# Deeper ring for the gathered down-projection rows: five slots, 45 rows per trip, and a new order of gathers, dot products and Pool subtractions

A Trainium2 kernel in raw Bass, reviewed for correctness before it was run.

## The reference

~~~python
import jax, jax.numpy as jnp
from jax import lax
import numpy as np
D_MODEL = 1024
BATCH = 1
SEQ = 512
DEPTH = 1
EPS = 1e-6
NEG_INF = -1e30
N_ATTN_HEADS = 8
ATTN_HEAD_DIM = 64
ATTN_V_DIM = 2 * ATTN_HEAD_DIM
QK_WIDTH = N_ATTN_HEADS * 2 * ATTN_HEAD_DIM
ATTN_WIDTH = N_ATTN_HEADS * ATTN_V_DIM
ROT_DIM = ATTN_HEAD_DIM // 4
ROPE_THETA = 500000.0
Q_BLOCK = 128
POOL_WINDOWS = (2, 4, 8, 16)
N_POOL_GROUPS = len(POOL_WINDOWS)
POOL_WIDTH = D_MODEL
POOL_GROUP_DIM = POOL_WIDTH // N_POOL_GROUPS
IN_WIDTH = 2 * QK_WIDTH + ATTN_WIDTH + POOL_WIDTH
N_BRANCHES = 2
N_MOD = 6
PEER_HEADS = 8
N_KEYS = 128
N_EXPERTS = N_KEYS * N_KEYS
PEER_QUERY_DIM = 256
PEER_HALF = PEER_QUERY_DIM // 2
PEER_TOPK = 16
PEER_TOKEN_BLOCK = 128
kernel_name = "hybrid_pool_diffattn_peer_block"
def rms_norm(x, gain):
    xf = x.astype(jnp.float32)
    y = xf * lax.rsqrt(jnp.mean(xf * xf, axis=-1, keepdims=True) + EPS)
    return (y * gain.astype(jnp.float32)).astype(x.dtype)
def rope_partial(t, cos, sin):
    half = ROT_DIM // 2
    c = cos[:, :, None, None, :]
    s = sin[:, :, None, None, :]
    t1 = t[..., :half].astype(jnp.float32)
    t2 = t[..., half:ROT_DIM].astype(jnp.float32)
    rot = jnp.concatenate([t1 * c - t2 * s, t2 * c + t1 * s], axis=-1).astype(t.dtype)
    return jnp.concatenate([rot, t[..., ROT_DIM:]], axis=-1)
def causal_multiscale_pool(xp):
    S = xp.shape[1]
    xf = xp.astype(jnp.float32)
    cs = jnp.cumsum(xf, axis=1)
    t = jnp.arange(S)
    outs = []
    for g, w in enumerate(POOL_WINDOWS):
        csg = cs[:, :, g]
        lag = jnp.pad(csg, ((0, 0), (w, 0), (0, 0)))[:, :S]
        cnt = jnp.minimum(t + 1, w).astype(jnp.float32)[None, :, None]
        outs.append((csg - lag) / cnt - xf[:, :, g])
    return jnp.stack(outs, axis=2).astype(xp.dtype)
def diff_attention(q, k, v, lam):
    S = q.shape[1]
    scale = ATTN_HEAD_DIM ** -0.5
    outs = []
    for i in range(S // Q_BLOCK):
        lo, hi = i * Q_BLOCK, (i + 1) * Q_BLOCK
        qb, kb, vb = q[:, lo:hi], k[:, :hi], v[:, :hi]
        s = jnp.einsum('bqhcd,bkhcd->bhcqk', qb, kb).astype(jnp.float32) * scale
        mask = (lo + jnp.arange(Q_BLOCK))[:, None] >= jnp.arange(hi)[None, :]
        p = jax.nn.softmax(jnp.where(mask, s, NEG_INF), axis=-1)
        a = p[:, :, 0] - lam * p[:, :, 1]
        outs.append(jnp.einsum('bhqk,bkhd->bqhd', a.astype(vb.dtype), vb))
    return jnp.concatenate(outs, axis=1)
def _peer_block(hb, ib, gb, down, up):
    u = down[ib]
    pre = jnp.einsum('td,thkd->thk', hb, u).astype(jnp.float32)
    w = (gb * jax.nn.gelu(pre, approximate=False)).astype(hb.dtype)
    return jnp.einsum('thk,thkd->td', w, up[ib])
def peer(h, w_query, sub_keys, down, up):
    B, S, D = h.shape
    T = B * S
    hf = h.reshape(T, D)
    q = (hf @ w_query).reshape(T, PEER_HEADS, 2, PEER_HALF)
    s = jnp.einsum('thpd,pkd->thpk', q, sub_keys).astype(jnp.float32)
    sv, si = lax.top_k(s, PEER_TOPK)
    cand = (sv[:, :, 0, :, None] + sv[:, :, 1, None, :]).reshape(T, PEER_HEADS, PEER_TOPK * PEER_TOPK)
    cand_idx = (si[:, :, 0, :, None] * N_KEYS + si[:, :, 1, None, :]).reshape(T, PEER_HEADS, PEER_TOPK * PEER_TOPK)
    top_s, top_pos = lax.top_k(cand, PEER_TOPK)
    idx = jnp.take_along_axis(cand_idx, top_pos, axis=-1)
    g = jax.nn.softmax(top_s, axis=-1)
    nb = T // PEER_TOKEN_BLOCK
    out = lax.map(
        lambda a: _peer_block(a[0], a[1], a[2], down, up),
        (hf.reshape(nb, PEER_TOKEN_BLOCK, D),
         idx.reshape(nb, PEER_TOKEN_BLOCK, PEER_HEADS, PEER_TOPK),
         g.reshape(nb, PEER_TOKEN_BLOCK, PEER_HEADS, PEER_TOPK)))
    return out.reshape(B, S, D)
def setup_inputs(seed: int = 0) -> dict:
    key = jax.random.key(seed)
    ks = jax.random.split(key, 26)
    f32 = jnp.float32
    D, L = D_MODEL, DEPTH
    def nrm(k, shape, scale):
        return jax.random.normal(k, shape, f32) * scale
    return {
        'x': nrm(ks[0], (BATCH, SEQ, D), 1.0),
        'c': nrm(ks[1], (BATCH, D), 1.0),
        'positions': jax.random.randint(ks[2], (BATCH, 1), 0, 4096, jnp.int32) + jnp.arange(SEQ, dtype=jnp.int32)[None, :],
        'norm_mix_gain': 1.0 + nrm(ks[3], (L, D), 0.05),
        'norm_ffn_gain': 1.0 + nrm(ks[4], (L, D), 0.05),
        'w_ada': nrm(ks[5], (L, D, N_MOD * D), D ** -0.5),
        'b_ada': nrm(ks[6], (L, N_MOD * D), 0.02),
        'w_in': nrm(ks[7], (L, D, IN_WIDTH), D ** -0.5),
        'w_gate': nrm(ks[8], (L, D, N_BRANCHES * D), D ** -0.5),
        'b_gate': nrm(ks[9], (L, N_BRANCHES * D), 0.02),
        'pool_w': nrm(ks[10], (L, N_POOL_GROUPS, POOL_GROUP_DIM, POOL_GROUP_DIM), POOL_GROUP_DIM ** -0.5),
        'pool_scale': 1.0 + nrm(ks[11], (L, POOL_WIDTH), 0.1),
        'lambda_q1': nrm(ks[12], (L, ATTN_HEAD_DIM), 0.1),
        'lambda_k1': nrm(ks[13], (L, ATTN_HEAD_DIM), 0.1),
        'lambda_q2': nrm(ks[14], (L, ATTN_HEAD_DIM), 0.1),
        'lambda_k2': nrm(ks[15], (L, ATTN_HEAD_DIM), 0.1),
        'attn_subln_gain': 1.0 + nrm(ks[16], (L, ATTN_WIDTH), 0.05),
        'w_branch_pool': nrm(ks[17], (L, POOL_WIDTH, D), POOL_WIDTH ** -0.5),
        'w_branch_attn': nrm(ks[18], (L, ATTN_WIDTH, D), ATTN_WIDTH ** -0.5),
        'w_out': nrm(ks[19], (L, D, D), D ** -0.5),
        'peer_w_query': nrm(ks[20], (L, D, PEER_HEADS * PEER_QUERY_DIM), D ** -0.5),
        'peer_sub_keys': nrm(ks[21], (L, 2, N_KEYS, PEER_HALF), PEER_HALF ** -0.5),
        'peer_down': nrm(ks[22], (L, N_EXPERTS, D), D ** -0.5),
        'peer_up': nrm(ks[23], (L, N_EXPERTS, D), 0.3),
        'final_norm_gain': 1.0 + nrm(ks[24], (D,), 0.05),
    }
def reference(x, c, positions, norm_mix_gain, norm_ffn_gain, w_ada, b_ada, w_in, w_gate, b_gate,
              pool_w, pool_scale, lambda_q1, lambda_k1, lambda_q2, lambda_k2, attn_subln_gain,
              w_branch_pool, w_branch_attn, w_out, peer_w_query, peer_sub_keys, peer_down, peer_up,
              final_norm_gain):
    B, S, D = x.shape
    inv_freq = ROPE_THETA ** (-jnp.arange(0, ROT_DIM, 2, dtype=jnp.float32) / ROT_DIM)
    ang = positions.astype(jnp.float32)[..., None] * inv_freq
    cos, sin = jnp.cos(ang), jnp.sin(ang)
    c_act = jax.nn.silu(c)
    for l in range(DEPTH):
        mod = (c_act @ w_ada[l] + b_ada[l]).reshape(B, N_MOD, D)
        shift_m, scale_m, gate_m, shift_f, scale_f, gate_f = [mod[:, i, None, :] for i in range(N_MOD)]
        h = rms_norm(x, norm_mix_gain[l]) * (1.0 + scale_m) + shift_m
        proj = h @ w_in[l]
        q, k, v, xp = jnp.split(proj, [QK_WIDTH, 2 * QK_WIDTH, 2 * QK_WIDTH + ATTN_WIDTH], axis=-1)
        pooled = causal_multiscale_pool(xp.reshape(B, S, N_POOL_GROUPS, POOL_GROUP_DIM))
        ya = jnp.einsum('bsgc,gcd->bsgd', pooled, pool_w[l]).reshape(B, S, POOL_WIDTH) * pool_scale[l]
        y_pool = ya @ w_branch_pool[l]
        lam_init = 0.8 - 0.6 * float(np.exp(-0.3 * l))
        lam = (jnp.exp(jnp.sum(lambda_q1[l] * lambda_k1[l]).astype(jnp.float32))
               - jnp.exp(jnp.sum(lambda_q2[l] * lambda_k2[l]).astype(jnp.float32)) + lam_init)
        qh = rope_partial(q.reshape(B, S, N_ATTN_HEADS, 2, ATTN_HEAD_DIM), cos, sin)
        kh = rope_partial(k.reshape(B, S, N_ATTN_HEADS, 2, ATTN_HEAD_DIM), cos, sin)
        vh = v.reshape(B, S, N_ATTN_HEADS, ATTN_V_DIM)
        o = diff_attention(qh, kh, vh, lam)
        o = rms_norm(o, attn_subln_gain[l].reshape(N_ATTN_HEADS, ATTN_V_DIM)) * (1.0 - lam_init)
        y_attn = o.reshape(B, S, ATTN_WIDTH) @ w_branch_attn[l]
        gates = jax.nn.sigmoid(h @ w_gate[l] + b_gate[l]).reshape(B, S, N_BRANCHES, D)
        merged = gates[:, :, 0] * y_pool + gates[:, :, 1] * y_attn
        x = x + gate_m * (merged @ w_out[l])
        h2 = rms_norm(x, norm_ffn_gain[l]) * (1.0 + scale_f) + shift_f
        x = x + gate_f * peer(h2, peer_w_query[l], peer_sub_keys[l], peer_down[l], peer_up[l])
    return rms_norm(x, final_norm_gain)
_drawn_inputs = setup_inputs
def setup_inputs(seed=0):
    import zlib
    import numpy as np
    out = dict(_drawn_inputs(seed))
    spreads = {}
    factors = {'b_gate': 8.0,
     'lambda_q1': 3.389,
     'lambda_q2': 8.0,
     'lambda_k2': 3.013,
     'attn_subln_gain': 3.405,
     'norm_ffn_gain': 3.048}
    for name, (base, spread) in spreads.items():
        noise = np.random.default_rng([zlib.crc32(name.encode()), seed]).standard_normal(out[name].shape)
        drawn = base * np.exp(spread * noise) if base else spread * noise
        out[name] = __import__('jax').numpy.asarray(drawn.astype(out[name].dtype))
    for name, factor in factors.items():
        out[name] = (out[name] * factor).astype(out[name].dtype)
    return out
~~~

## The kernel before

This version passed the check below.

Parts that the change does not touch are left out, as marked.

~~~python
import concourse.bass as bass
from concourse import mybir
from contextlib import ExitStack
import numpy as np
P = 128
D = 1024
S = 512
KT = D // P
TB = S // P
CH = 256
HEADS = 8
HD = 64
ROT = 16
WINDOWS = (2, 4, 8, 16)
PADW = 16
NKEYS = 128
PH = 8
TOPK = 16
EPS = 1e-6
LAM_INIT = 0.8 - 0.6 * float(np.exp(-0.3 * 0))
DTB = 3
DT = DTB * P
ET = 128
UN = 16
BT = 8
GC = 16
GG = 8
DN0 = 20
DNA = 16
DNB = 20
DN = DNA + DNB
DR = 3
EXP_AT = 11
ROWS = 44
NEG = -3.0e38
MASKED = -1.0e30
MAGIC = 12582912.0
TWO_PI = (6.28125, 0.0019350051879882812, 3.0199157663446332e-07)
PI_BELOW = 3.1415925
C_ID, C_ROT, C_MASK, C_FREQ, C_INV, C_IOTA = 0, 128, 256, 384, 385, 401
C_W = 401 + 128
K_C, K_BADA, K_BGATE, K_PSCALE, K_GMIX, K_GFFN, K_SUBLN = 0, 8, 56, 72, 80, 88, 96
K_W = 104
STAGES = (("xp", 4), ("gateA", 4), ("pool", 1), ("branchP", 4), ("gateB", 4), ("q", 4), ("k", 4),
          ("v", 4), ("branchA", 4), ("out", 4), ("query", 8))
def chunk_plan():
    return [(s, c) for s, n in STAGES for c in range(n)]
CHUNKS = chunk_plan()
FIRST = {s: CHUNKS.index((s, 0)) for s, _ in STAGES}
def stream_plan():
    order = [("ada", j, r) for j in range(2) for r in range(4)]
    late = [("ada", j, r) for j in range(2, 6) for r in range(4)]
    for n in range(len(CHUNKS)):
        order.append(("w", n))
        if n >= FIRST["pool"] - 3 and late:
            order.append(late.pop(0))
    return order
STREAM = stream_plan()
AT = {item: n for n, item in enumerate(STREAM)}
RAW_SLOTS = 3
def after_batch(b):
    first = DNA + b + b // 4
    return [first] + ([first + 1] if b % 4 == 3 else [])
def rows_of_batch(b):
    return list(range(2 * b, 2 * b + 2)) if b < 4 else list(range(3 * b - 4, 3 * b - 1))
def tile_plan():
    tiles = []
    for s, c in CHUNKS:
        if s == "pool":
            tiles += [(s, n, "dve") for n in range(8)]
        elif s == "v":
            tiles += [(s, c * TB + tb, "act") for tb in range(TB)]
        else:
            who = "dve" if s in ("branchP", "branchA", "out") else "act"
            tiles += [(s, 2 * c + n, who) for n in range(2)]
    tiles += [("score", n, "act") for n in range(16)]
    tiles += [("h2tok", n, "dve") for n in range(2)]
    tiles += [("x1tok", n, "act") for n in range(8)]
    tiles += [("gaterow", n, "dve") for n in range(2)]
    return tiles
TILES = tile_plan()
TILE_AT = {(k, i): n for n, (k, i, _) in enumerate(TILES)}
def emptied(kind, index):
    n = TILE_AT[kind, index]
    who = TILES[n][2]
    return who, sum(1 for t in TILES[:n + 1] if t[2] == who)
def layer(nc, consts, chans, rows, xT_d, pos_d, subk_d, ada_d, wdram, downT, down, up, gmat, ged, x1d, gated, out):
    f32, f32r = mybir.dt.float32, mybir.dt.float32r
    i32, u32 = mybir.dt.int32, mybir.dt.uint32
    ALU, ACT, AX = mybir.AluOpType, mybir.ActivationFunctionType, mybir.AxisListType
    with ExitStack() as ctx:
        def sem(name):
            return ctx.enter_context(nc.semaphore(name))
        region = ctx.enter_context(nc.sbuf_tensor("region_base", [P, 1], f32))
        base = 64
        taken = [0]
        def place(name, shape, dt, kb):
            lead = int(kb * 1024) - base
            with ExitStack() as tmp:
                if lead > 0:
                    tmp.enter_context(nc.sbuf_tensor(name + "_lead", [P, lead // 4], f32))
                t = tmp.enter_context(nc.sbuf_tensor(name, shape, dt))
            return t
        low = [0.25]
        def small(name, shape, dt=f32):
# ... lines 106 to 108 left out
            assert low[0] <= 12, low[0]
            return t
        cst = small("cst", [P, C_W])
        chan = small("chan", [P, K_W])
# ... lines 113 to 162 left out
        rms1 = place("rms1", [P, S], f32, 205)
        prob = place("prob", [P, 2, 2, S], f32, 68)
        comb = place("comb", [P, 2, S], f32, 76)
        combT = place("combT", [P, 2, S], f32, 80)
        rms_o = place("rms_o", [P, 2, S], f32, 68)
        sqo = place("sqo", [P, HEADS, S], f32, 84)
        tmpo = place("tmpo", [P, KT, S], f32, 132)
        x1T = place("x1T", [P, KT, S], f32, 132)
        h2T = place("h2T", [P, KT, S], f32, 148)
        q2T = place("q2T", [P, 2 * PH, S], f32, 68)
        s_all = place("s_all", [P, TB, 2 * PH, NKEYS], f32, 12)
        oh_eq = place("oh_eq", [P, 2, 2, BT, P], f32r, 60)
        gstage = place("gstage", [P, 2, ET, GC], f32, 44)
        ohI_hi = place("ohI_hi", [P, 2, BT, P], f32r, 76)
        ohI_lo = place("ohI_lo", [P, 2, BT, P], f32r, 84)
        s_cur = place("s_cur", [P, 2 * PH, NKEYS], f32, 132)
        s_left = place("s_left", [P, 2 * PH, NKEYS], f32, 140)
        cand_left = place("cand_left", [P, PH, TOPK * TOPK], f32, 140)
        onehot = place("onehot", [P, PH, TOPK, TOPK], f32, 140)
        dot_junk = place("dot_junk", [P, D], f32, 140)
        cand = place("cand", [P, PH, TOPK, TOPK], f32, 148)
        draw = place("draw", [P, DR, D], f32, 156)
        dhi = place("dhi", [P, DR, KT, P], f32r, 168)
        dlo = [place(f"dlo{n}", [P, KT, P], f32r, kb) for n, kb in enumerate((92, 96, 185))]
        d_ring = place("d_ring", [P, 2, D], f32, 36)
        x1stage = place("x1stage", [P, TB, D], f32, 164)
        uraw = place("uraw", [P, 4, D], f32, 20)
        uhi = place("uhi", [P, 4, D], f32r, 44)
        ulo = place("ulo", [P, 4, D], f32r, 60)
        gein = place("gein", [P, 4, DT], f32, 76)
        wf = place("wf", [P, 2, DT], f32, 82)
        w_hi = place("w_hi", [P, 4, DT], f32r, 85)
        w_lo = place("w_lo", [P, 4, DT], f32r, 91)
        gtile = place("gtile", [P, 2, DT // GC, GG * GC], f32, 100)
        zeros = place("zeros", [P, S], f32r, 124)
        gain_row = place("gain_row", [P, D], f32, 128)
        u_ring = place("u_ring", [P, 8, D], f32, 148)
        yrow = place("yrow", [P, TB, D], f32, 132)
        x1tok = place("x1tok", [P, TB, D], f32, 164)
        bias_row = place("bias_row", [P, D], f32, 132)
        at = [181.0]
        def scratch(name, shape, dt=f32):
            t = place(name, shape, dt, at[0])
            at[0] += ((int(np.prod(shape[1:])) * 4 + 63) // 64) * 64 / 1024
            assert at[0] <= 207, at
            return t
        h2row = scratch("h2row", [P, D])
        gate_row = scratch("gate_row", [P, D])
        idx3 = scratch("idx3", [P, P + UN], i32)
        assert 3 * ROWS <= P + UN
        share3 = scratch("share3", [P, P])
        picked = scratch("picked", [P, 3, P])
# ... lines 215 to 230 left out
        at = [204.5]
        pre3 = scratch("pre3", [P, 3 * ROWS])
        pre_s = scratch("pre_s", [P, ROWS])
        idxd = scratch("idxd", [P, ROWS], i32)
        gel3 = scratch("gel3", [P, P])
        wexp = scratch("wexp", [P, P])
# ... lines 237 to 241 left out
        bank = ctx.enter_context(nc.psum_tensor("bank", [P, 8, S], f32))
# ... lines 243 to 286 left out
        exp_done = sem("exp_done")
        picked_ready = sem("picked_ready")
        pickT_ready = sem("pickT_ready")
        pickTs_ready = sem("pickTs_ready")
# ... lines 291 to 294 left out
        g_stored = [sem(f"g_stored{n}") for n in range(2)]
        idx_ready = sem("idx_ready")
        draw_in = [sem(f"draw_in{n}") for n in range(DR)]
        uraw_in = [sem(f"uraw_in{n}") for n in range(4)]
        dhi_ready = sem("dhi_ready")
        dlo_ready = sem("dlo_ready")
        pre_done = sem("pre_done")
        ge_ready = sem("ge_ready")
        ge_stored = [sem(f"ge_stored{n}") for n in range(2)]
        ge_in = [sem(f"ge_in{n}") for n in range(4)]
        uhi_ready = sem("uhi_ready")
        ulo_ready = sem("ulo_ready")
        g_in = [sem(f"g_in{n}") for n in range(2)]
        g_free = sem("g_free")
        up_done = sem("up_done")
        wf_ready = sem("wf_ready")
        whi_ready = sem("whi_ready")
        wlo_ready = sem("wlo_ready")
        zeros_ready = sem("zeros_ready")
        psum_done = sem("psum_done")
        idxd_ready = sem("idxd_ready")
        idxc_ready = sem("idxc_ready")
        pool_step = sem("pool_step")
        dve_step = sem("dve_step")
        d_in = [sem(f"d_in{n}") for n in range(2)]
        u_in = [sem(f"u_in{n}") for n in range(8)]
        dot_done = sem("dot_done")
        sum_done = sem("sum_done")
        pre3_ready = sem("pre3_ready")
        gel3_ready = sem("gel3_ready")
        rows_free = sem("rows_free")
        x1b_in = sem("x1b_in")
        y_ready = sem("y_ready")
        ss_ready = sem("ss_ready")
        out_ready = sem("out_ready")
        out_stored = sem("out_stored")
        block = ctx.enter_context(nc.Block())
        def wait_emptied(eng, kind, index):
            who, n = emptied(kind, index)
            eng.wait_ge(act_emptied if who == "act" else dve_emptied, n)
        def raw_arrived(eng, n):
            eng.wait_ge(raw_in[n % RAW_SLOTS], 16 * (n // RAW_SLOTS + 1))
        def raw_w(n):
            return raw[:, AT["w", n] % RAW_SLOTS, :].rearrange("p (k n) -> p k n", k=KT)
        N_OP = dict(norm1=0, pooled=8, ya=16, o=24, merged=32, norm2=40)
        N_MEAN = dict(norm1=0, o=1, norm2=1 + HEADS)
        UNITS = [(h, qb) for h in range(HEADS) for qb in range(TB)]
        @block.sync
        def _(sp):
            sp.dma_start(cst[:, :], consts).then_inc(const_in, 16)
            sp.dma_start(chan[:, :], chans).then_inc(const_in, 16)
            sp.dma_start(xT[:, :, :], xT_d).then_inc(xT_in, 16)
            for n, item in enumerate(STREAM):
                if n >= RAW_SLOTS:
                    sp.wait_ge(raw_free, n - RAW_SLOTS + 1)
                if item[0] == "ada":
                    src = ada_d[item[1], item[2]]
                else:
                    src = wdram[CHUNKS[item[1]][0]][CHUNKS[item[1]][1]]
                sp.dma_start(raw[:, n % RAW_SLOTS, :], src).then_inc(raw_in[n % RAW_SLOTS], 16)
# ... lines 355 to 368 left out
            def load_down(i, j):
                sp.wait_ge(dlo_ready, i + 1)
                sp.dma_start(draw[:, (j + 1) % DR, :], downT[bass.ds(i, 1)].rearrange("a p n -> (a p) n"))\
                  .then_inc(draw_in[(j + 1) % DR], 16)
            for i in range(DN0):
# ... lines 374 to 381 left out
            def load_up(i, slot):
                sp.wait_ge(ulo_ready, i + 1)
                sp.dma_start(uraw[:, slot, :], up[bass.ds(i * P, P), :]).then_inc(uraw_in[slot], 16)
            for n in range(2):
                sp.wait_ge(ge_stored[n], 16 * ET // 2)
# ... lines 387 to 390 left out
            with sp.Fori(0, ET // UN) as it:
                for e in range(UN):
                    if e % GG == 0:
                        half = e // GG
                        sp.wait_ge(g_free, 2 * it + half + 1)
                        sp.dma_start(gtile[:, half],
                                     gmat[:, :, bass.ds(it * UN + e, GG), :]
                                     .rearrange("c p i t -> p c (i t)")).then_inc(g_in[half], 16)
                    sp.wait_ge(wf_ready, it * UN + e + 1)
                    sp.dma_start(gein[:, e % 4, :],
                                 ged[bass.ds(it * UN + e, 1)].rearrange("a p n -> (a p) n"))\
                      .then_inc(ge_in[e % 4], 16)
                    load_up(it * UN + e, e % 4)
# ... lines 404 to 415 left out
        def _(pe):
            def mm3(dst, lhi, llo, rhi, rlo, first, last):
                pe.matmul(dst, lhi, rhi, start=first, stop=False)
                pe.matmul(dst, lhi, rlo, start=False, stop=False)
                return pe.matmul(dst, llo, rhi, start=False, stop=last)
            def free_bank(t):
                if t >= 4:
# ... lines 423 to 452 left out
            def attention():
                def scores(u):
                    h, qb = UNITS[u]
                    par, n = u % 2, (qb + 1) * P
                    if u >= 2:
                        pe.wait_ge(prob_ready, 2 * (u - 1))
                    else:
                        wait_emptied(pe, "v", 4 * TB - 1)
                    for c in range(2):
# ... lines 462 to 465 left out
                def values(u):
                    h, qb = UNITS[u]
                    pe.wait_ge(trs_ready, u + 1)
                    if qb == 0 and h >= 2:
                        pe.wait_ge(o_ready, h - 1)
                    for kb in range(qb + 1):
                        last = pe.matmul(bank[:, 6 + h % 2, qb * P:(qb + 1) * P],
                                         v_t[:, kb, h * P:(h + 1) * P],
                                         combT[:, u % 2, kb * P:(kb + 1) * P],
                                         start=(kb == 0), stop=(kb == qb))
                    last.then_inc(pv_ready, 1)
                pe.wait_ge(rot_used, 2 * HEADS)
                scores(0)
                scores(1)
                for u, (h, qb) in enumerate(UNITS):
                    pe.wait_ge(comb_ready, u + 1)
                    if u >= 2:
                        pe.wait_ge(trs_ready, u - 1)
                    for kb in range(qb + 1):
                        last = pe.transpose(bank[:, 4 + u % 2, kb * P:(kb + 1) * P],
                                            comb[:, u % 2, kb * P:(kb + 1) * P], ident)
                    last.then_inc(tr_ready, 1)
                    if u + 2 < len(UNITS):
# ... lines 489 to 498 left out
            t = 0
            for n, (stage, c) in enumerate(CHUNKS):
                if n in ada_before:
                    ada_columns(ada_before[n])
# ... lines 503 to 527 left out
                elif stage == "v":
                    for tb in range(TB):
# ... lines 530 to 535 left out
                        t += 1
                else:
                    for m in range(2):
                        free_bank(t)
# ... lines 540 to 561 left out
            pe.wait_ge(h2_ready, 8)
            for src, tiles in ((h2T, [6, 7]), (x1T, list(range(8)))):
                for n in tiles:
                    tb, half = n // 2, n % 2
# ... lines 566 to 588 left out
            with pe.Fori(0, DTB) as tb:
                for j in range(DNA):
                    down_products(tb * DN + DN0 + j, DN0 + j)
                pe.wait_ge(picked_ready, tb + 1)
                for n in range(3):
                    last = pe.transpose(bank[:, 4, n * P:(n + 1) * P], picked[:, n, :], ident)
# ... lines 595 to 631 left out
        def _(act):
# ... lines 633 to 776 left out
            act.sem_inc(ge_ready, 2)
            def down_hi(j, tb=None):
                slot, use = (j + 1) % DR, (j + DR) // DR if (j + 1) % DR else (j + 1) // DR
                act.wait_ge(draw_in[slot], 16 * use if tb is None else tb * (16 * DN // DR) + 16 * use)
                act.activation(dhi[:, slot].rearrange("p a b -> p (a b)"), draw[:, slot, :], ACT.Copy)\
                   .then_inc(dhi_ready, 1)
            def down_tile(i, j, tb=None):
                act.wait_ge(pre_done, i + 1)
                if j >= 2:
                    act.wait_ge(ge_stored[j % 2], 16 * (j // 2) if tb is None
                                else tb * (16 * DN // 2) + 16 * (j // 2))
                act.activation(ge[:, j % 2, :], bank[:, 6 + j % 2, 0:DT], ACT.Gelu)\
# ... lines 789 to 851 left out
        def _(dve):
# ... lines 853 to 900 left out
            def inverse_root(n, dst=rms1[:, :]):
                dve.wait_ge(root_ready, n + 1)
                dve.reciprocal(dst, dst)
                dve.drain()
            def lo_part(dst, src, hi, count, scalar=None, op=ALU.add):
                dve.wait_ge(ahi_ready, count)
                if scalar is None:
                    ins = dve.tensor_tensor(dst, src, hi.bitcast(f32), ALU.subtract)
                else:
                    ins = dve.scalar_tensor_tensor(dst, src, scalar, hi.bitcast(f32), op, ALU.subtract)
                return ins.then_inc(alo_ready, 1)
            dve.memset(ones[:, :], 1.0)
            dve.memset(eps_t[:, :], EPS)
# ... lines 914 to 925 left out
            for k in range(KT):
                dve.scalar_tensor_tensor(tmp1[:, k, :], xT[:, k, :], scaleA[:, k:k + 1], rms1[:, :],
                                         ALU.mult, ALU.mult).then_inc(part_ready, 1)
            dve.sem_inc(root_used, 1)
            follow(0)
            for k in range(KT):
# ... lines 932 to 935 left out
            dve.drain()
            dve.sem_inc(pads, 1)
            dve.wait_ge(pos_in, 48)
            ang, turns = rope_w[:, 0, :], rope_w[:, 1, :]
            dve.tensor_copy(turns, pos_i[:, :])
            dve.drain()
            dve.tensor_scalar(ang, turns, cst[:, C_FREQ:C_FREQ + 1], None, ALU.mult)
            dve.drain()
            for n, shift in ((0, 0.0), (1, 0.25)):
                arg = rope_w[:, 2 + n, :]
                dve.tensor_scalar(turns, ang, 1.0 / (2 * np.pi), shift, ALU.mult, ALU.add)
                dve.drain()
                dve.tensor_scalar(turns, turns, MAGIC, None, ALU.add)
                dve.drain()
                dve.tensor_scalar(turns, turns, -MAGIC, None, ALU.add)
                dve.drain()
                dve.scalar_tensor_tensor(arg, turns, -TWO_PI[0], ang, ALU.mult, ALU.add)
# ... lines 953 to 956 left out
                if n:
                    dve.tensor_scalar(arg, arg, np.pi / 2, None, ALU.add)
                    dve.drain()
                dve.tensor_scalar(arg, arg, PI_BELOW, -PI_BELOW, ALU.min, ALU.max).then_inc(sin_arg, 1)
                dve.drain()
            for n in range(2):
# ... lines 963 to 965 left out
                dve.drain()
            dve.sem_inc(lam_arg, 1)
            dve.wait_ge(lam_exp, 1)
            dve.tensor_tensor(neglam[:, :], lamt[:, 3:4], lamt[:, 2:3], ALU.subtract)
            dve.drain()
            dve.tensor_scalar(neglam[:, :], neglam[:, :], -LAM_INIT, None, ALU.add)
            def pooling(i):
                w = WINDOWS[i // 2]
# ... lines 974 to 993 left out
            def attention():
                def maxima(u):
# ... lines 996 to 1003 left out
                    dve.drain()
                    dve.tensor_scalar(att_bias[:, par, :], att_max[:, par, :], -(HD ** -0.5), None, ALU.mult)\
                       .then_inc(max_ready, 1)
                maxima(0)
                maxima(1)
                for u, (h, qb) in enumerate(UNITS):
                    par, n = u % 2, (qb + 1) * P
                    dve.wait_ge(prob_ready, 2 * (u + 1))
# ... lines 1012 to 1017 left out
                    dve.tensor_scalar(comb[:, par, 0:n], prob[:, par, 1, 0:n], att_neg[:, par:par + 1],
                                      None, ALU.mult)
                    dve.drain()
                    dve.scalar_tensor_tensor(comb[:, par, 0:n], prob[:, par, 0, 0:n],
# ... lines 1022 to 1025 left out
                for h in range(HEADS):
# ... lines 1027 to 1030 left out
                    dve.drain()
                    dve.sem_inc(root_used, 1)
                    dve.tensor_scalar(tmpo[:, h, :], tmpo[:, h, :], 1.0 - LAM_INIT, None, ALU.mult)\
                       .then_inc(part_ready, 1)
                    dve.drain()
                    lo_part(r1_lo[:, h, :], tmpo[:, h, :], r1_hi[:, h, :], 24 + h + 1)
            for n, (stage, c) in enumerate(CHUNKS):
                if n + 1 < len(CHUNKS):
                    follow(n + 1)
# ... lines 1040 to 1044 left out
                elif stage == "pool":
                    for i in range(8):
# ... lines 1047 to 1049 left out
                        dve.drain()
                        dve.sem_inc(dve_emptied, 1)
                elif stage == "branchP":
                    for m in range(2):
# ... lines 1054 to 1058 left out
                elif stage in ("q", "k") or (stage == "v" and c == 0):
                    done = 2 * (n - FIRST["q"])
                    for r in range(max(0, done - 2), done):
                        dve.wait_ge(rot_ready, r + 1)
                        if r == 0:
                            dve.wait_ge(sin_done, 2)
                        dst = (qT if r < HEADS else kT)[:, r % HEADS, :]
                        dve.tensor_tensor(q_tmp[:, 0, :], q_raw[:, r % 2, :], rope_cos[:, :], ALU.mult)
                        dve.tensor_tensor(q_tmp[:, 1, :], bank[:, 4 + r % 2, :], rope_sin[:, :], ALU.mult)
# ... lines 1068 to 1082 left out
                elif stage == "out":
                    if c == 0:
                        dve.wait_ge(xR_in, 16)
                    for m in range(2):
# ... lines 1087 to 1097 left out
                        if i == KT - 1:
                            dve.sem_inc(x1sq_ready, 1)
                    if c == 3:
                        dve.scalar_tensor_tensor(scaleF[:, :], modc[:, 32:40], 1.0,
# ... lines 1102 to 1109 left out
                        for k in range(KT):
                            dve.tensor_scalar(h2T[:, k, :], h2T[:, k, :], modc[:, 24 + k:25 + k], None,
                                              ALU.add).then_inc(h2_ready, 1)
            for n in range(2):
# ... lines 1114 to 1139 left out
            def route(n):
# ... lines 1141 to 1150 left out
                dve.tensor_tensor(logit[:, :, :], best[:, :, :],
                                  best[:, :, 0:1].broadcast_to([P, PH, TOPK]), ALU.subtract)\
                   .then_inc(logit_ready, 1)
                dve.tensor_scalar(best_ab[:, 0], best_at[:, :, :], 4, None, ALU.logical_shift_right)
                dve.tensor_scalar(best_ab[:, 1], best_at[:, :, :], TOPK - 1, None, ALU.bitwise_and)
                dve.drain()
                dve.tensor_copy(best_f[:, :, :, :], best_ab[:, :, :, :])
# ... lines 1158 to 1161 left out
                                      ALU.is_equal)
                    dve.drain()
                    dve.tensor_tensor(onehot[:, :], onehot[:, :],
                                      top_f[:, :, x].unsqueeze(2).broadcast_to(grid), ALU.mult)
                    dve.drain()
                    dve.tensor_reduce(picked[:, x, :].rearrange("p (a b) -> p a b", a=PH), onehot[:, :],
                                      AX.X, ALU.add)
                    dve.drain()
                dve.wait_ge(exp_done, n + 1)
                dve.tensor_reduce(expsum[:, :], expo[:, :, :], AX.X, ALU.add)
                dve.drain()
                dve.reciprocal(expsum[:, :], expsum[:, :])
                dve.drain()
                return dve.tensor_tensor(picked[:, 2, :].rearrange("p (a b) -> p a b", a=PH),
                                         expo[:, :, :], expsum[:, :].unsqueeze(2)
                                         .broadcast_to([P, PH, TOPK]), ALU.mult)
            dve.wait_ge(cur_ready, 1)
            route(0)
            dve.drain()
            dve.scalar_tensor_tensor(idx3[:, 0:P], picked[:, 0, :], float(NKEYS), picked[:, 1, :],
                                     ALU.mult, ALU.add)
            dve.tensor_copy(share3[:, :], picked[:, 2, :])
            dve.drain()
            dve.sem_inc(idx_ready, 1)
            dve.sem_inc(dot_done, 2)
            with dve.Fori(0, DTB) as tb:
                dve.wait_ge(cur_ready, tb + 2)
                dve.sem_inc(dve_step, 1)
                route(tb + 1).then_inc(picked_ready, 1)
                dve.wait_ge(pickTs_ready, tb + 1)
                dve.tensor_tensor(gT_lo[:, :], bank[:, 4, 2 * P:3 * P], gT_hi[:, :].bitcast(f32),
                                  ALU.subtract)
                dve.drain()
                for b in range(P // BT):
                    par, t0 = b % 2, b * BT
                    pair = [P, 2, BT, P]
                    dve.wait_ge(gmm, tb * (P // BT) + b + 1)
                    dve.tensor_tensor(oh_eq[:, par], ijT[:, :, t0:t0 + BT].unsqueeze(3).broadcast_to(pair),
                                      iota.unsqueeze(1).unsqueeze(1).broadcast_to(pair), ALU.is_equal)
                    dve.drain()
                    for dst, g in ((ohI_hi, gT_hi), (ohI_lo, gT_lo)):
                        last = dve.tensor_tensor(dst[:, par], oh_eq[:, par, 0].bitcast(f32),
                                                 g[:, t0:t0 + BT].bitcast(f32).unsqueeze(2)
                                                 .broadcast_to([P, BT, P]), ALU.mult)
                    last.then_inc(oh_ready, 1)
                    for k in rows_of_batch(b):
                        dve.wait_ge(d_in[k % 2], tb * (8 * ROWS) + 16 * (k // 2 + 1))
                        dve.tensor_tensor_reduce(out=dot_junk[:, :], in0=d_ring[:, k % 2, :],
                                                 in1=h2row[:, :], scale=1.0, scalar=0.0, op0=ALU.mult,
                                                 op1=ALU.add, accum_out=pre_s[:, k:k + 1])\
                           .then_inc(dot_done, 1)
                        dve.drain()
                dve.tensor_copy(pre3[:, bass.ds(tb * ROWS, ROWS)], pre_s[:, :])
                dve.drain()
            dve.sem_inc(pre3_ready, 1)
            dve.sem_inc(rows_free, 1)
            dve.wait_ge(pre_done, ET)
            dve.memset(zeros[:, :].bitcast(f32), 0.0)
            dve.memset(accum[:, :], 0.0)
            dve.drain()
            for s_, n in ((zeros_ready, 1), (wf_ready, 4), (ulo_ready, 4), (g_free, 2), (sum_done, 8)):
                dve.sem_inc(s_, n)
            def up_lo(n, slot):
                dve.wait_ge(uhi_ready, n + 1)
                dve.tensor_tensor(ulo[:, slot, :], uraw[:, slot, :], uhi[:, slot, :].bitcast(f32),
                                  ALU.subtract).then_inc(ulo_ready, 1)
            up_lo(0, 0)
            dve.wait_ge(gel3_ready, 1)
            dve.tensor_tensor(wexp[:, :], gel3[:, :], share3[:, :], ALU.mult)
            dve.drain()
            with dve.Fori(0, ET // UN) as it:
                dve.tensor_copy(wexp_s[:, :], wexp[:, bass.ds(it * UN, UN)])
                dve.drain()
                for e in range(UN):
                    i = it * UN + e
                    if e % GG == 0:
# ... lines 1238 to 1251 left out
                    if e % GG == GG - 1:
                        dve.sem_inc(g_free, 1)
            dve.drain()
            dve.wait_ge(x1b_in, 48)
            dve.wait_ge(psum_done, 1)
            for tb in (3, 0, 1, 2):
                src = accum[:, :] if tb == 3 else bank[:, 2 * tb:2 * tb + 2, :].rearrange("p a b -> p (a b)")
                dve.tensor_tensor(yrow[:, tb, :], src, gate_row[:, :], ALU.mult)
                dve.drain()
                dve.tensor_tensor(yrow[:, tb, :], yrow[:, tb, :], x1tok[:, tb, :], ALU.add)\
                   .then_inc(y_ready, 1)
            dve.wait_ge(ss_ready, 1)
            dve.reciprocal(fin_ss[:, 2, :], fin_ss[:, 1, :])
            dve.drain()
            for tb in range(TB):
                dve.scalar_tensor_tensor(yrow[:, tb, :], yrow[:, tb, :], fin_ss[:, 2, tb:tb + 1],
                                         gain_row[:, :], ALU.mult, ALU.mult).then_inc(out_ready, 1)
        @block.gpsimd
        def _(pool):
            pool.sem_inc(dlo_ready, DR)
            def down_lo(i, j):
                slot = (j + 1) % DR
                pool.wait_ge(dhi_ready, i + 1)
                pool.tensor_tensor(dlo[slot][:, :, :].rearrange("p a b -> p (a b)"), draw[:, slot, :],
                                   dhi[:, slot].rearrange("p a b -> p (a b)").bitcast(f32), ALU.subtract)\
                    .then_inc(dlo_ready, 1)
            for i in range(DN0 + DR):
                down_lo(i, i)
            with pool.Fori(0, DTB) as tb:
                for j in range(DNA):
                    down_lo(tb * DN + DN0 + DR + j, DN0 + DR + j)
                pool.wait_ge(idx_ready, 1)
                pool.wait_ge(dot_done, tb * ROWS + 2)
                pool.sem_inc(pool_step, 1)
                pool.tensor_copy(idxd[:, :], idx3[:, bass.ds(tb * ROWS, ROWS)]).then_inc(idxd_ready, 1)
                pool.wait_ge(idxd_ready, tb + 1)
                pool.sem_inc(pool_step, 1)
                for b in range(P // BT):
                    for j in after_batch(b):
                        down_lo(tb * DN + DN0 + DR + j, DN0 + DR + j)
                    for k in rows_of_batch(b):
                        pool.wait_ge(dot_done, tb * ROWS + k + 1)
                        pool.sem_inc(pool_step, 1)
                        pool.indirect_dma_start(
                            out=d_ring[:, k % 2, :], out_offset=None, in_=down,
                            in_offset=bass.IndirectOffsetOnAxis(ap=idxd[:, k:k + 1], axis=0))\
                            .then_inc(d_in[k % 2], 16)
            pool.wait_ge(rows_free, 1)
            pool.wait_ge(pre_done, ET)
            pool.wait_ge(sum_done, 8)
            pool.sem_inc(pool_step, 1)
            pool.tensor_copy(idxc[:, :], idx3[:, 0:UN]).then_inc(idxc_ready, 1)
            with pool.Fori(0, ET // UN) as it:
                pool.wait_ge(idxc_ready, it + 1)
                pool.sem_inc(pool_step, 1)
                for e in range(UN):
                    slot = e % 8
                    pool.wait_ge(sum_done, it * UN + e + 1)
                    pool.sem_inc(pool_step, 1)
                    pool.indirect_dma_start(
                        out=u_ring[:, slot, :], out_offset=None, in_=up,
                        in_offset=bass.IndirectOffsetOnAxis(ap=idxc[:, e:e + 1], axis=0))\
                        .then_inc(u_in[slot], 16)
                for slot in range(8):
                    pool.wait_ge(u_in[slot], it * (16 * UN // 8) + 16 * (UN // 8))
                pool.sem_inc(pool_step, 1)
                pool.tensor_copy(idxc[:, :], idx3[:, bass.ds((it + 1) * UN, UN)]).then_inc(idxc_ready, 1)
def constants():
    c = np.zeros((P, C_W), np.float32)
    c[:, C_ID:C_ID + P] = np.eye(P)
    inv = (500000.0 ** (-np.arange(0, ROT, 2) / ROT)).astype(np.float32)
    for p in range(P):
# ... lines 1324 to 1328 left out
        if r < ROT:
            c[p, C_FREQ] = inv[r % (ROT // 2)]
    c[:, C_MASK:C_MASK + P] = np.where(np.arange(P)[:, None] >= np.arange(P)[None, :], 0.0, MASKED)
    c[:, C_INV:C_INV + 16] = 1.0 / np.arange(1, 17)
    c[:, C_IOTA:C_IOTA + P] = np.arange(P)
    return c
def kernel(**inputs):
    import concourse.bacc as bacc
    from concourse.bass_utils import run_bass_kernel_spmd
    a = {k: np.asarray(v) for k, v in inputs.items()}
    def chunks(w):
        n = w.shape[1]
        return np.ascontiguousarray(w.reshape(KT, P, n // CH, CH).transpose(2, 1, 0, 3).reshape(n // CH, P, KT * CH))
    def columns(v):
        return v.reshape(-1, P).T
    w_in, w_gate = a["w_in"][0], a["w_gate"][0]
    arrays = {
        "consts": constants(),
        "chans": np.ascontiguousarray(np.concatenate(
            [columns(a[k].reshape(-1)) for k in ("c", "b_ada", "b_gate", "pool_scale", "norm_mix_gain",
                                                 "norm_ffn_gain", "attn_subln_gain")], axis=1)),
        "rows": np.ascontiguousarray(np.broadcast_to(np.concatenate(
            [a["final_norm_gain"], a["b_ada"][0, 5 * D:], a["lambda_q1"][0], a["lambda_k1"][0],
             a["lambda_q2"][0], a["lambda_k2"][0]])[None, :], (P, 2 * D + 4 * HD))),
        "xT": np.ascontiguousarray(a["x"][0].T.reshape(KT, P, S).transpose(1, 0, 2)),
        "pos": np.ascontiguousarray(np.broadcast_to(a["positions"], (P, S))),
# ... lines 1355 to 1364 left out
        "downT": np.ascontiguousarray(a["peer_down"][0].reshape(ET, P, KT, P).transpose(0, 3, 2, 1)
                                      .reshape(ET, P, D)),
        "down": np.ascontiguousarray(a["peer_down"][0]), "up": np.ascontiguousarray(a["peer_up"][0]),
    }
    nc = bacc.Bacc("TRN2", target_bir_lowering=False, num_devices=1)
    t = {k: nc.dram_tensor("in_" + k, v.shape, mybir.dt.from_np(v.dtype), kind="ExternalInput").ap()
         for k, v in arrays.items()}
    gmat = nc.dram_tensor("gmat", (DT // GC, P, ET, GC), mybir.dt.float32, kind="Internal").ap()
    ged = nc.dram_tensor("ged", (ET, P, DT), mybir.dt.float32, kind="Internal").ap()
    gated = nc.dram_tensor("gated", (P, D), mybir.dt.float32, kind="Internal").ap()
    x1d = nc.dram_tensor("x1d", (P, TB, D), mybir.dt.float32, kind="Internal").ap()
    out = nc.dram_tensor("out", (TB, P, D), mybir.dt.float32, kind="ExternalOutput").ap()
    wdram = {s: t["w_" + s] for s, _ in STAGES}
    layer(nc, t["consts"], t["chans"], t["rows"], t["xT"], t["pos"], t["subk"], t["ada"], wdram,
          t["downT"], t["down"], t["up"], gmat, ged, x1d, gated, out)
    r = run_bass_kernel_spmd(nc, [{"in_" + k: v for k, v in arrays.items()}], core_ids=[0])
    return r.results[0]["out"].reshape(1, S, D)
~~~

## The change

The direct path for one token block gathers rows of `down` by index and takes their dot product with `h2row` on the Vector engine. The change widens the gather ring from two slots to five, using space that `route` needs only until `picked_ready`. It primes five gathers as soon as routing of the trip is finished and issues each later gather as a slot frees, ahead of the `down_lo` work of the batch. Each batch after the first takes three dot products back to back with one drain, so gather latency is hidden and the Vector engine stalls less.

~~~diff
--- before.py
+++ after.py
@@ -30,9 +30,10 @@
 DNB = 20
 DN = DNA + DNB
 DR = 3
 EXP_AT = 11
-ROWS = 44
+DROWS = 5
+ROWS = 45
 NEG = -3.0e38
 MASKED = -1.0e30
 MAGIC = 12582912.0
 TWO_PI = (6.28125, 0.0019350051879882812, 3.0199157663446332e-07)
@@ -61,9 +62,9 @@
 def after_batch(b):
     first = DNA + b + b // 4
     return [first] + ([first + 1] if b % 4 == 3 else [])
 def rows_of_batch(b):
-    return list(range(2 * b, 2 * b + 2)) if b < 4 else list(range(3 * b - 4, 3 * b - 1))
+    return list(range(3 * b - 3, 3 * b)) if b else []
 def tile_plan():
     tiles = []
     for s, c in CHUNKS:
         if s == "pool":
@@ -183,9 +184,9 @@
         cand = place("cand", [P, PH, TOPK, TOPK], f32, 148)
         draw = place("draw", [P, DR, D], f32, 156)
         dhi = place("dhi", [P, DR, KT, P], f32r, 168)
         dlo = [place(f"dlo{n}", [P, KT, P], f32r, kb) for n, kb in enumerate((92, 96, 185))]
-        d_ring = place("d_ring", [P, 2, D], f32, 36)
+        d_ring = [place(f"d_ring{n}", [P, D], f32, kb) for n, kb in enumerate((36, 40, 144, 148, 152))]
         x1stage = place("x1stage", [P, TB, D], f32, 164)
         uraw = place("uraw", [P, 4, D], f32, 20)
         uhi = place("uhi", [P, 4, D], f32r, 44)
         ulo = place("ulo", [P, 4, D], f32r, 60)
@@ -315,9 +316,9 @@
         idxd_ready = sem("idxd_ready")
         idxc_ready = sem("idxc_ready")
         pool_step = sem("pool_step")
         dve_step = sem("dve_step")
-        d_in = [sem(f"d_in{n}") for n in range(2)]
+        d_in = [sem(f"d_in{n}") for n in range(DROWS)]
         u_in = [sem(f"u_in{n}") for n in range(8)]
         dot_done = sem("dot_done")
         sum_done = sem("sum_done")
         pre3_ready = sem("pre3_ready")
@@ -1182,9 +1183,9 @@
                                      ALU.mult, ALU.add)
             dve.tensor_copy(share3[:, :], picked[:, 2, :])
             dve.drain()
             dve.sem_inc(idx_ready, 1)
-            dve.sem_inc(dot_done, 2)
+            dve.sem_inc(dot_done, DROWS)
             with dve.Fori(0, DTB) as tb:
                 dve.wait_ge(cur_ready, tb + 2)
                 dve.sem_inc(dve_step, 1)
                 route(tb + 1).then_inc(picked_ready, 1)
@@ -1204,14 +1205,14 @@
                                                  g[:, t0:t0 + BT].bitcast(f32).unsqueeze(2)
                                                  .broadcast_to([P, BT, P]), ALU.mult)
                     last.then_inc(oh_ready, 1)
                     for k in rows_of_batch(b):
-                        dve.wait_ge(d_in[k % 2], tb * (8 * ROWS) + 16 * (k // 2 + 1))
-                        dve.tensor_tensor_reduce(out=dot_junk[:, :], in0=d_ring[:, k % 2, :],
+                        dve.wait_ge(d_in[k % DROWS], tb * (16 * ROWS // DROWS) + 16 * (k // DROWS + 1))
+                        dve.tensor_tensor_reduce(out=dot_junk[:, :], in0=d_ring[k % DROWS][:, :],
                                                  in1=h2row[:, :], scale=1.0, scalar=0.0, op0=ALU.mult,
                                                  op1=ALU.add, accum_out=pre_s[:, k:k + 1])\
                            .then_inc(dot_done, 1)
-                        dve.drain()
+                    dve.drain()
                 dve.tensor_copy(pre3[:, bass.ds(tb * ROWS, ROWS)], pre_s[:, :])
                 dve.drain()
             dve.sem_inc(pre3_ready, 1)
             dve.sem_inc(rows_free, 1)
@@ -1280,23 +1281,29 @@
             with pool.Fori(0, DTB) as tb:
                 for j in range(DNA):
                     down_lo(tb * DN + DN0 + DR + j, DN0 + DR + j)
                 pool.wait_ge(idx_ready, 1)
-                pool.wait_ge(dot_done, tb * ROWS + 2)
+                pool.wait_ge(dot_done, tb * ROWS + DROWS)
                 pool.sem_inc(pool_step, 1)
                 pool.tensor_copy(idxd[:, :], idx3[:, bass.ds(tb * ROWS, ROWS)]).then_inc(idxd_ready, 1)
                 pool.wait_ge(idxd_ready, tb + 1)
                 pool.sem_inc(pool_step, 1)
+                pool.wait_ge(picked_ready, tb + 1)
+                def gather(k):
+                    pool.wait_ge(dot_done, tb * ROWS + k + 1)
+                    pool.sem_inc(pool_step, 1)
+                    pool.indirect_dma_start(
+                        out=d_ring[k % DROWS][:, :], out_offset=None, in_=down,
+                        in_offset=bass.IndirectOffsetOnAxis(ap=idxd[:, k:k + 1], axis=0))\
+                        .then_inc(d_in[k % DROWS], 16)
+                for k in range(DROWS):
+                    gather(k)
                 for b in range(P // BT):
+                    for k in rows_of_batch(b):
+                        if k + DROWS < ROWS:
+                            gather(k + DROWS)
                     for j in after_batch(b):
                         down_lo(tb * DN + DN0 + DR + j, DN0 + DR + j)
-                    for k in rows_of_batch(b):
-                        pool.wait_ge(dot_done, tb * ROWS + k + 1)
-                        pool.sem_inc(pool_step, 1)
-                        pool.indirect_dma_start(
-                            out=d_ring[:, k % 2, :], out_offset=None, in_=down,
-                            in_offset=bass.IndirectOffsetOnAxis(ap=idxd[:, k:k + 1], axis=0))\
-                            .then_inc(d_in[k % 2], 16)
             pool.wait_ge(rows_free, 1)
             pool.wait_ge(pre_done, ET)
             pool.wait_ge(sum_done, 8)
             pool.sem_inc(pool_step, 1)
~~~

## The check

The check is the build for the chip, then a run in the instruction-level simulator with its race detector on. The run must end, and the outputs must be finite and agree with the reference within bounds. The ways it can end:

A. it passes
B. a data race: two accesses to the same memory (SBUF, PSUM or DRAM) that nothing orders, a PSUM bank conflict among them
C. a semaphore race: a wait that different increments can meet, or an increment or clear that is not ordered with a wait and can change what the wait sees
D. deadlock or hang: instructions wait on each other for ever, whether the build finds the cycle, the simulator stops, or the run times out
E. NaN or inf turns up in an output or on the way
F. wrong values: finite, but they differ from the reference by more than the check allows
G. a read of memory that was never written or still holds another tile's data, or an access out of bounds
H. the build refuses the kernel: no space, an operand or instruction that the hardware rules do not allow, or a check of the builder such as low-precision accumulation
I. the chip stops the program with an error

## The review, before the run

**Space.** The slots are 36-40, 40-44, 144-148, 148-152 and 152-156 KB.
- The first two are the old ring.
- The other three lie over the upper half of `s_left`/`cand_left`/`onehot` (140-148) and over `cand` (148-156). They miss `dot_junk` (140-144), `s_cur` (132-140) and `draw` (from 156).
- Only DVE uses those route buffers. `pool.wait_ge(picked_ready, tb + 1)` puts the DMAs after this trip's route. The next route follows every `d_in` wait and a drain.
- `u_ring` (148-180) is written after `rows_free`, so it is safe against ring slots 3 and 4.

**Counts.**
- `rows_of_batch` gives nothing for b=0 and 3b-3..3b-1 otherwise, so 0..44 are each covered once.
- 45 is 9 × 5, so slots line up across trips. Each `d_in` gains 144 per trip, which equals `16 * ROWS // DROWS`.
- `dot_done` starts at 5. Gather k waits for `tb*45 + k + 1`, which means dot k-5 is finished. One DMA is in flight per semaphore.
- `idxd` is rewritten after `dot_done >= tb*45 + 5`, when all earlier dots are done.

**Extents.** 3 × 45 = 135 fits the 144 columns of `idx3`. The last `idxc` copy already read columns 128-143, so they must have been initialised. `pre3`, `pre_s` and `idxd` round to the same 64-byte sizes as before.

**Deadlock.**
- Pool has done 16 + 3 tiles of lead before it waits for `picked_ready`. Route needs ACT's exponent, not later Pool work.
- In batch b Pool needs the dots of batch b. Those need gathers issued no later than the first one of Pool batch b-1.
- PE tile j needs the `down_lo` that Pool issued at least two batches earlier. All dependencies point backwards.

**First doubtful place: `dot_junk`.**
- All three `tensor_tensor_reduce` of a batch write the whole of `dot_junk[:, :]`. The change moved `dve.drain()` out of the `k` loop.
- The waits in between are on `d_in[k % DROWS]`. Gathers for three consecutive rows are primed or issued on earlier dots. For rows 0, 1 and 2 all DMAs start before any dot, so `d_in` does not carry completion of dot k to dot k+1.
- `then_inc(dot_done, 1)` is waited on by Pool alone. Gather k+5 is the first thing that follows dot k.
- So nothing but issue order separates two overlapping writes on one pipelined engine. The Trainium skill's VectorE page warns that the engine's own pipeline flush is not a visibility fence. It measures read-after-write, so write-after-write is the open question. The `pre_s` columns are disjoint and drained before the copy.

**Second doubtful place: the tail of Pool's loop.**
- Pool performs 23 + 108 = 131 `down_lo`, three beyond the 128 tiles PE uses. Before, they stood ahead of the last gathers.
- Now gather 44 is issued in batch 14, before tiles 128, 129 and 130. Those write `dlo` at 92-96, 96-100 and 185-189.
- `w_lo` occupies 91-97 and `gate_row` 185-189. No PE wait covers these last increments of `dlo_ready`.
- The only visible chain to DVE is `idxc_ready`, then the `u_ring` DMA, then `u_in`. If the first `w_lo` write precedes DVE's first `u_in` wait, in lines not shown, the two writes are unordered.

**Numerics.** The dot products and their order are unchanged. Values should agree if the run gets that far.

The place that deserves the least trust is the repeated write of `dot_junk` without a drain, then the trailing `down_lo` against `w_lo`.

Chances: A 39%, B 48%, C 2%, D 4%, E 1%, F 2%, G 2%, H 1%, I 1%.
Forecast: B

## The result

The version failed with a data race.

~~~text
RaceCondition: Single-core race (core 0)
WRITE(dot_junk) without proper synchronization with prior op WRITE(dot_junk) which is DVE instruction #874, but this WRITE is only synchronized with DVE instructions through #871.
Prior Instruction I-9812 : DVE TENSOR_TENSOR_REDUCE wait:S[d_in0]>=R[DVE_tmp_9809] out=[dt.float32@dot_junk_set:[[1024, 128], [1, 1024]], dt.float32@pre_s_set:[[45, 128], [1, 1]]] in=[dt.float32@d_ring0_set:[[1024, 128], [1, 1024]], dt.float32@h2row_set:[[1024, 128], [1, 1024]], 0, 1] isa_opcode=174 verify=True op_name=TENSOR_TENSOR_REDUCE rd1_en=True subdim=0 shape=CustomDveShape.TTSS imm2=0.0 row=1 perf_max=0 stateful=False 
Current Instruction I-9814 : DVE TENSOR_TENSOR_REDUCE wait:S[d_in1]>=R[DVE_tmp_9809] out=[dt.float32@dot_junk_set:[[1024, 128], [1, 1024]], dt.float32@pre_s_set+1:[[45, 128], [1, 1]]] in=[dt.float32@d_ring1_set:[[1024, 128], [1, 1024]], dt.float32@h2row_set:[[1024, 128], [1, 1024]], 0, 1] isa_opcode=174 verify=True op_name=TENSOR_TENSOR_REDUCE rd1_en=True subdim=0 shape=CustomDveShape.TTSS imm2=0.0 row=1 perf_max=0 stateful=False 
~~~

## The repair

A later version passed the same check. Against the failing version:

~~~diff
--- before.py
+++ after.py
@@ -1205,19 +1205,19 @@
                                                  g[:, t0:t0 + BT].bitcast(f32).unsqueeze(2)
                                                  .broadcast_to([P, BT, P]), ALU.mult)
                     last.then_inc(oh_ready, 1)
                     for k in rows_of_batch(b):
                         dve.wait_ge(d_in[k % DROWS], tb * (16 * ROWS // DROWS) + 16 * (k // DROWS + 1))
                         dve.tensor_tensor_reduce(out=dot_junk[:, :], in0=d_ring[k % DROWS][:, :],
                                                  in1=h2row[:, :], scale=1.0, scalar=0.0, op0=ALU.mult,
                                                  op1=ALU.add, accum_out=pre_s[:, k:k + 1])\
                            .then_inc(dot_done, 1)
-                    dve.drain()
+                        dve.drain()
                 dve.tensor_copy(pre3[:, bass.ds(tb * ROWS, ROWS)], pre_s[:, :])
                 dve.drain()
             dve.sem_inc(pre3_ready, 1)
             dve.sem_inc(rows_free, 1)
             dve.wait_ge(pre_done, ET)
             dve.memset(zeros[:, :].bitcast(f32), 0.0)
             dve.memset(accum[:, :], 0.0)
             dve.drain()
             for s_, n in ((zeros_ready, 1), (wf_ready, 4), (ulo_ready, 4), (g_free, 2), (sum_done, 8)):
~~~

## Why

**The fault.** Three dot products of a batch write the same scratch, `out=dot_junk[:, :]`, on the Vector engine. In the version before, each was followed by `dve.drain()` inside `for k in rows_of_batch(b):`. The change moved that drain out one level, so it runs once per batch. Between two dots of a batch only `dve.wait_ge(d_in[k % DROWS], ...)` remains.

**What the message names.** The prior instruction reads `d_ring0` and puts its accumulator in `pre_s_set`, so it is row 0. The current one reads `d_ring1` and writes `pre_s_set+1`, so it is row 1. `rows_of_batch(0)` is empty and `rows_of_batch(1)` is rows 0, 1 and 2, so both lie in batch 1. The message does not name the trip of the `Fori`.

**The numbers.** In batch 1 the code issues the `oh_eq` comparison, a drain, two multiplies into `ohI_hi` and `ohI_lo`, then row 0 and row 1. If row 0 is #874, the two multiplies are #873 and #872. That leaves #871 for the drain or, if drains carry no number, for the comparison that it covers. "Only synchronized with DVE instructions through #871" therefore means that the last ordering row 1 has is the drain after `oh_eq`. This matching is inferred from code order.

**Why the wait on `d_in` does not help.** A `d_in` wait could carry a dot's completion only through Pool, since Pool waits for `dot_done` before a gather. `dot_done` gets `DROWS` = 5 credits up front, and gather k waits for `tb*45 + k + 1`. Gathers 0 to 4 therefore need no dot of their own trip. Later, gather k needs dot k-5, never dot k-1. So the `d_in` wait of row k says nothing about row k-1. With the old two-slot ring gather k needed dot k-2, which also left row k-1 uncovered; the per-row drain supplied that order.

**The repair.** The printed diff only moves `dve.drain()` back into the `k` loop. Each dot is then complete before the next one writes `dot_junk`. That is real ordering, so it cures the fault and does not merely quiet the check.

The other parts of the change stay as they were: the five ring slots, 45 rows, the `picked_ready` wait, the priming of five gathers and the `down_lo` work moved after them. The repaired version passed with all of them, so none of them causes this failure. The accumulator columns of `pre_s` differ from row to row and were still drained before `dve.tensor_copy(pre3...)`.

**What is not settled.** Giving each of the three rows its own scratch, with one drain per batch, would also remove the overlapping write; not run. The runs shown do not tell how much time the per-row drain costs.

## On a chip

Nothing shown says that a chip would give wrong results. No code shown reads `dot_junk` as a result, and the sums go to separate columns of `pre_s`, so two overlapping writes of the scratch would spoil only discarded bytes. The VectorE page of the Trainium skill measures stale read-after-write with no semaphore between two Vector instructions, but has no measurement of write-after-write.

## The review in hindsight

The review was right in letter and in place. The step that decided it was to ask what each `d_in` wait carries: "For rows 0, 1 and 2 all DMAs start before any dot, so `d_in` does not carry completion of dot k to dot k+1." Rows 0 and 1 are the pair that the tool printed.

It left more doubt than the code did, giving A 39% and calling write-after-write "the open question". For a chip that is fair, but the check counts as a race two writes of one range by the Vector engine with no wait or drain that covers the first.

The second suspicion, the trailing `down_lo` against `w_lo`, did not show up: the repaired version keeps that order and passed.

## What to carry to other kernels

When a drain is hoisted out of a loop, list every buffer that two successive trips both touch and at least one of them writes, scratch outputs included, and find what else orders those accesses. The fact that nobody reads a junk output does not exempt it from the race check. A wait on a ring's arrival semaphore orders an engine behind its own instructions only as far as the producer waited for them, directly or through others, before that fill; in this ring of five slots that reaches the use five rows back, not the previous one.
